# A change to a kernel

A Trainium2 kernel in raw Bass. Each change is traced through the code before it is run; then its result is given, and at the end why.

## The inputs

From the reference program:

~~~python
D_MODEL = 1024
BATCH = 1
SEQ = 256
DEPTH = 2
GRID_W = 64
RMS_EPS = 1e-6
NA_HEADS = 8
NA_HEAD_DIM = 64
NA_WIDTH = NA_HEADS * NA_HEAD_DIM
NA_KR = 8
NA_KC = 16
NA_QC = 16
NA_KCB = 2 * NA_QC
NA_NCB = GRID_W // NA_QC
FN_GROUPS = 8
FN_GROUP_DIM = 64
FN_WIDTH = FN_GROUPS * FN_GROUP_DIM
EVEN_IN = 3 * NA_WIDTH + FN_WIDTH
EVEN_MIX = NA_WIDTH + FN_WIDTH
ML_HEADS = 8
ML_QK_DIM = 64
ML_V_DIM = 128
ML_QK_WIDTH = ML_HEADS * ML_QK_DIM
ML_WIDTH = ML_HEADS * ML_V_DIM
ML_CHUNK = 64
ODD_IN = 2 * ML_QK_WIDTH + 2 * ML_WIDTH + 4 * ML_HEADS
MOE_GROUPS = 4
MOE_EXPERTS_PER_GROUP = 8
MOE_EXPERTS = MOE_GROUPS * MOE_EXPERTS_PER_GROUP
MOE_TOP_K = 2
MOE_FF = 512
MOE_BLOCK = 256
N_EVEN = (DEPTH + 1) // 2
N_ODD = DEPTH // 2
kernel_name = 'hybrid_natten_fnet_mlstm_hmoe_encoder'
_drawn_inputs = setup_inputs
def setup_inputs(seed: int = 0) -> dict:
    key = jax.random.key(seed)
    ks = jax.random.split(key, 21)
    nrm = lambda k, shape, scale: scale * jax.random.normal(k, shape, jnp.float32)
    gate_base = jnp.asarray([0.0, 3.0, 0.0, 3.0], jnp.float32)[None, :, None]
    od_gate_bias = (gate_base + nrm(ks[9], (N_ODD, 4, ML_HEADS), 0.1)).reshape(N_ODD, 4 * ML_HEADS)
    return {
        'x': nrm(ks[0], (BATCH, SEQ, D_MODEL), 1.0),
        'ev_norm': 1.0 + nrm(ks[1], (N_EVEN, D_MODEL), 0.05),
        'ev_w_in': nrm(ks[2], (N_EVEN, D_MODEL, EVEN_IN), D_MODEL ** -0.5),
        'ev_q_gain': 1.0 + nrm(ks[3], (N_EVEN, NA_HEAD_DIM), 0.05),
        'ev_k_gain': 1.0 + nrm(ks[4], (N_EVEN, NA_HEAD_DIM), 0.05),
        'ev_rel_bias': nrm(ks[5], (N_EVEN, NA_HEADS, 2 * NA_KR - 1, 2 * NA_KC - 1), 0.1),
        'ev_w_out': nrm(ks[6], (N_EVEN, EVEN_MIX, D_MODEL), EVEN_MIX ** -0.5),
        'od_norm': 1.0 + nrm(ks[7], (N_ODD, D_MODEL), 0.05),
        'od_w_in': nrm(ks[8], (N_ODD, D_MODEL, ODD_IN), D_MODEL ** -0.5),
        'od_gate_bias': od_gate_bias,
        'od_h_gain': 1.0 + nrm(ks[10], (N_ODD, ML_WIDTH), 0.05),
        'od_w_out': nrm(ks[11], (N_ODD, ML_WIDTH, D_MODEL), ML_WIDTH ** -0.5),
        'moe_norm': 1.0 + nrm(ks[12], (DEPTH, D_MODEL), 0.05),
        'moe_w_rg': nrm(ks[13], (DEPTH, D_MODEL, MOE_GROUPS), D_MODEL ** -0.5),
        'moe_b_rg': nrm(ks[14], (DEPTH, MOE_GROUPS), 0.01),
        'moe_w_re': nrm(ks[15], (DEPTH, D_MODEL, MOE_EXPERTS), D_MODEL ** -0.5),
        'moe_b_re': nrm(ks[16], (DEPTH, MOE_EXPERTS), 0.01),
        'moe_w_gate': nrm(ks[17], (DEPTH, MOE_EXPERTS, D_MODEL, MOE_FF), D_MODEL ** -0.5),
        'moe_w_up': nrm(ks[18], (DEPTH, MOE_EXPERTS, D_MODEL, MOE_FF), D_MODEL ** -0.5),
        'moe_w_down': nrm(ks[19], (DEPTH, MOE_EXPERTS, MOE_FF, D_MODEL), MOE_FF ** -0.5),
    }
def setup_inputs(seed=0):
    import zlib
    import numpy as np
    out = dict(_drawn_inputs(seed))
    spreads = {}
    factors = {}
    for name, (base, spread) in spreads.items():
        noise = np.random.default_rng([zlib.crc32(name.encode()), seed]).standard_normal(out[name].shape)
        drawn = base * np.exp(spread * noise) if base else spread * noise
        out[name] = jnp.asarray(drawn.astype(out[name].dtype))
    for name, factor in factors.items():
        out[name] = (out[name] * factor).astype(out[name].dtype)
    return out
~~~

## The kernel

This version passes the check below. Parts that the changes do not touch are left out, as marked.

~~~python
from contextlib import ExitStack
import numpy as np
import concourse.bass as bass
from concourse import mybir
P = 128
F32 = mybir.dt.float32
I32 = mybir.dt.int32
ALU = mybir.AluOpType
ACT = mybir.ActivationFunctionType
AX = mybir.AxisListType.X
ENG = mybir.EngineType
D = 1024
T = 256
TT = T // P
DC = D // P
EPS = 1e-6
GRID_W = 64
# ... lines 18 to 22 left out
REL_SIZE = REL_R * REL_C
BIAS_ROWS = 6
ML_DV = 128
VE = ML_DV + 1
# ... lines 27 to 32 stand in the diff
MAX_ROUNDS = T // CAP
DN_ROWS = FF // P
COLS = D // QUAD
SLOTS = 11
SLOT = 4096
PIECES = 3 * EXPERTS
LOOP_AT = EXPERTS // 2
STATIC = EXPERTS - 1
APART = (0, STATIC - 1)
NEG = -1e30
G_EV, G_HEADS = 0, DC
G_ROWS = 2 * DC
C_IDENT = 0
C_TRI = C_IDENT + P
C_ONES = C_TRI + P
C_SLOTID = C_ONES + P
C_RANKW = C_SLOTID + T + CAP
C_THR = C_RANKW + EXPERTS
C_COMMON = C_THR + MAX_ROUNDS
# ... lines 52 to 59 left out
def shape_constants():
    common = np.zeros((P, C_COMMON), np.float32)
    p = np.arange(P)
    common[:, C_IDENT:C_TRI] = np.eye(P)
# ... lines 64 to 70 stand in the diff
    ang = 2 * np.pi * ((t[:, None] * t[None, 0:HALF]) % T) / T
    norm = 1.0 / np.sqrt(T * 64)
    seq = np.concatenate([np.cos(ang), np.sin(ang)], axis=1) * norm
    l0[:, C0_SEQ:C0_CH] = seq.reshape(TT, P, 2 * HALF).transpose(1, 0, 2).reshape(P, -1)
    c = np.arange(64)
    ang = 2 * np.pi * ((c[:, None] * c[None, :]) % 64) / 64
    for j, m in enumerate((np.cos(ang), -np.sin(ang), np.sin(ang))):
# ... lines 78 to 97 left out
def build(nc, a, out):
    ctx = ExitStack()
    with ctx:
        def sb(name, width, dt=F32):
            return ctx.enter_context(nc.sbuf_tensor(name, [P, width], dt))
        def sem(name):
            return ctx.enter_context(nc.semaphore(name))
        mem = sb("mem", SLOTS * SLOT + AREA)
        x = sb("x", TT * D)
        g_rows = sb("g_rows", P)
# ... lines 108 to 118 stand in the diff
            return mem[:, PLACE[n] * SLOT:(PLACE[n] + 1) * SLOT]
        def carve(at, sizes):
            views, o = {}, 0
            for name, n in sizes:
# ... lines 123 to 127 left out
        x3 = x[:, :].rearrange("p (t d) -> p t d", t=TT)
        x_in = slot(6)[:, 0:TT * D].rearrange("p (t d) -> p t d", t=TT)
        def g_norm(n):
            return (g_cols[:, G_EV:G_EV + DC], g_dealt[:, 0:DC], g_dealt[:, 2 * DC:3 * DC], g_dealt[:, DC:2 * DC])[n]
        g_moe = (g_norm(1), g_norm(3))
        def xnT_of(n):
            at = area if n % 2 else slot(4) if n == 0 else slot(3)
            return at[:, 0:DC * T].rearrange("p (c t) -> p c t", c=DC)
        ident = cst[:, C_IDENT:C_TRI]
        tri = cst[:, C_TRI:C_ONES]
        ones = cst[:, C_ONES:C_SLOTID]
# ... lines 139 to 144 stand in the diff
            return psum[:, (b + 4) % 8, :]
        def xT_bank(n, p):
            return bank(p + 4 if n == 2 else p)
        n_a = 4 + 2
        n_c = 6 + 2
        ORDER_C = (0, 1, 4, 5, 2, 3)
        BANK_C = (4, 2, 4, 6, 4, 6)
# ... lines 152 to 175 left out
        s_load = {n: sem(f"loaded_{n}") for n in
# ... lines 177 to 187 left out
        s_rs = sem("inv_rms_ready")
        s_xTp = sem("xnT_in_psum")
        s_xTv = sem("xnT_copied")
# ... lines 191 to 196 stand in the diff
        s_uv = {ph: sem(f"u_copied_dve_{ph}") for ph in "AC"}
        s_qsq = sem("qk_squared")
        s_qms = sem("qk_mean_square")
# ... lines 200 to 222 left out
        once_a_layer = {n: sem(n) for n in ("logits", "gsub", "gexp", "esub", "eexp", "rank", "count")}
# ... lines 224 to 254 left out
        A = {**carve(area, [("bias", BIAS_ROWS * HEADS * GRID_W), ("st", 160)]),
# ... lines 256 to 260 left out
        C = {**carve(area, [("gtok", TT * 32), ("gw", 3 * TT * 16), ("gT", 4 * T), ("F", 2 * T), ("a", 2 * T),
                            ("nM", 2 * T), ("E", 2 * T), ("aT", 64), ("st", 160), ("parts", T), ("fold", 32)]),
             **carve(slot(9), [(f"W{h}", 3 * T) for h in range(HEADS // 2)]),
             **carve(slot(10), [(f"W{h}", 3 * T) for h in range(HEADS // 2, HEADS)]),
             **carve(slot(3), [("xnT", DC * T), ("qkT", 8 * T)]),
             **carve(slot(4), [("qk", TT * 1024), ("lcst", C1_SIZE)]),
# ... lines 267 to 271 left out
        M = {**carve(area[:, 0:DC * T], [("xT", DC * P), ("GT", TT * P), ("y", COLS), ("sg", P), ("h", P),
# ... lines 273 to 309 left out
        Ss_m = M["Ss"].rearrange("p (t e s) -> p t e s", t=TT, e=QUAD)
# ... lines 311 to 314 left out
        rk3 = M["rank"].rearrange("p (t e) -> p t e", t=TT)
# ... lines 316 to 327 left out
        def _(sp):
# ... lines 329 to 331 left out
            for j in range(n_a):
                dst = dense_slot("A", j).rearrange("p (c n) -> p c n", c=DC)
                if j == 0:
                    half = DC // 2
# ... lines 336 to 345 left out
            def expert_piece(ph, l, n):
                p, kind = divmod(n, 3)
                if n == PIECES - 1:
                    rows = a["moe_w_down"][l, p - 1].rearrange("(p r) f -> p r f", r=DN_ROWS)
                    to, half = piece_slot(ph, n).rearrange("p (r f) -> p r f", r=DN_ROWS), DN_ROWS // 2
                    sp.dma_start(to[:, 0:half], rows[:, 0:half]).then_inc(s_hd, 16)
                    sp.dma_start(to[:, half:DN_ROWS], rows[:, half:DN_ROWS]).then_inc(arrived[ph, n][0], 16)
# ... lines 353 to 431 left out
        def _(pool):
            def bcast(row, n):
                return row.rearrange("(o n) -> o n", o=1).broadcast_to([P, n])
            pool.wait_ge(s_load["x"], 16)
            pool.wait_ge(s_load["x_low"], 16)
# ... lines 437 to 440 left out
            for r in range(2):
                for k in range(BIAS_ROWS):
                    base = (k + 5 - r) * REL_C + (REL_C // 2 - (GRID_W - 1))
                    src = bass.AP(tensor=a["ev_rel_bias"].tensor, offset=base,
                                  ap=[[1, GRID_W], [REL_SIZE, HEADS], [1, GRID_W]])
                    pool.dma_start(bias_a[GRID_W * r:GRID_W * (r + 1), k], src).then_inc(s_load["bias"], 16)
            pool.wait_ge(s_load["bias"], 16 * 2 * BIAS_ROWS)
            pool.wait_ge(s_load["lc0"], 16)
# ... lines 449 to 455 stand in the diff
                pool.dma_start(route[:, l, :, GROUPS:ROUTE],
                               a["moe_w_re"][l].rearrange("(p c) n -> p c n", p=P)).then_inc(s_load["route"], 16)
                pool.dma_start(b_route[:, l * ROUTE:l * ROUTE + GROUPS],
                               bcast(a["moe_b_rg"][l], GROUPS)).then_inc(s_load["route"], 16)
                pool.dma_start(b_route[:, l * ROUTE + GROUPS:(l + 1) * ROUTE],
                               bcast(a["moe_b_re"][l], EXPERTS)).then_inc(s_load["route"], 16)
# ... lines 462 to 467 stand in the diff
                    pool.tensor_scalar(P_a[:, h % 4, t], P_a[:, h % 4, t],
                                       A["st"][:, 64 + 2 * h + t:65 + 2 * h + t], None, ALU.mult).then_inc(s_pn, 1)
            pool.wait_ge(used["B"], PIECES)
            pool.dma_start(C["lcst"], a["c_layer1"]).then_inc(s_load["lc1"], 16)
        @block.scalar
        def _(act):
            act.dma_start(g_rows[G_EV:G_EV + DC, :], a["ev_norm"].rearrange("l (c p) -> (l c) p", p=P)).then_inc(s_load["gains"], 16)
            act.dma_start(g_rows[G_HEADS:G_HEADS + DC, :], a["od_h_gain"].rearrange("l (c p) -> (l c) p", p=P)).then_inc(s_load["gains"], 16)
            act.dma_start(g_dealt[:, 0:2 * DC].rearrange("p (l c) -> p l c", l=2),
                          a["moe_norm"].rearrange("l (p c) -> p l c", c=DC)).then_inc(s_load["gmoe"], 16)
            act.dma_start(g_dealt[:, 2 * DC:3 * DC].rearrange("p (l c) -> p l c", l=1),
                          a["od_norm"].rearrange("l (p c) -> p l c", c=DC)).then_inc(s_load["gmoe"], 16)
            def norm(n):
                sq = SQ[n]
                for t in range(TT):
                    if n == 0:
                        act.wait_ge(s_load["x_low" if t else "x"], 16)
                    else:
                        act.wait_ge(s_x, TT * n - 1 + t)
                    nc.scalar.activation(sq[:, t * D:(t + 1) * D], (x3 if n else x_in)[:, t], ACT.Square,
                                         accum_out=small[:, 8 + t:9 + t]).then_inc(s_ssq, 1)
                if n % 2:
# ... lines 490 to 501 stand in the diff
            def moe(ph, l):
                s = ms[l]
                norm(2 * l + 1)
                act.wait_ge(s["gsub"], l + 1)
                nc.scalar.activation(M["st"][:, 0:8], M["st"][:, 0:8], ACT.Exp).then_inc(s["gexp"], 1)
                act.wait_ge(s["esub"], l + 1)
                nc.scalar.activation(M["st"][:, 20:22], M["st"][:, 20:22], ACT.Exp).then_inc(s["eexp"], 1)
                def copy_chunks(q):
                    act.wait_ge(s["disp"], 2 * q + 2)
                    for c in range(DC // 2):
                        nc.scalar.activation(xT_m[:, c], bank(6)[:, c * P:(c + 1) * P], ACT.Copy,
                                             scale=g_moe[l][:, c:c + 1]).then_inc(s["xT_a"], 1)
                def last_and_more():
                    act.wait_ge(s["rounds"], 1)
                    extra = act.value_load(extra_i[0:1, l:l + 1], min_val=0, max_val=EXPERTS * (MAX_ROUNDS - 1))
                    with act.Fori(0, extra + 1) as i:
                        act.wait_ge(s["more_pe"], i * 4 + 1)
                        for c in range(DC):
                            nc.scalar.activation(xT_m[:, c, 0:CAP], bank(6)[:, c * CAP:(c + 1) * CAP], ACT.Copy,
                                                 scale=g_moe[l][:, c:c + 1]).then_inc(s["more_act"], 1)
                        act.wait_ge(s["more_pe"], i * 4 + 3)
                        nc.scalar.activation(M["sg"], bank(4)[:, 0:P], ACT.Silu).then_inc(s["more_act"], 1)
                        nc.scalar.copy(M["GT"], bank(6)[:, 0:T]).then_inc(s["more_act"], 1)
                        act.wait_ge(s["more_pe"], i * 4 + 4)
                        nc.scalar.copy(M["y"], bank(5)[:, 0:COLS]).then_inc(s["more_act"], 1)
                for e in range(STATIC):
# ... lines 528 to 532 left out
                    nc.scalar.activation(M["sg"], bank(4)[:, 0:P], ACT.Silu).then_inc(s["silu"], 1)
                    act.wait_ge(s["gtp"], e + 1)
                    nc.scalar.copy(M["GT"], bank(6)[:, 0:T]).then_inc(s["gtc"], 1)
# ... lines 536 to 538 left out
                    nc.scalar.copy(M["y"], bank(5)[:, 0:COLS]).then_inc(s["y"], 1)
                act.wait_ge(s["done"], 1)
                for part in range(TT if l == 0 else 1):
                    for g in (1, 3):
# ... lines 543 to 545 left out
                        nc.scalar.copy(x_g, total_g).then_inc(s["final_a"], 1)
            norm(0)
            for k, name in enumerate(("ev_q_gain", "ev_k_gain")):
                for half in range(2):
                    act.dma_start(small[64 * half:64 * half + 64, k:k + 1],
                                  a[name].rearrange("o d -> d o")).then_inc(s_load["qkgain"], 16)
            for b in range(4):
                act.wait_ge(used["A"], b + 1)
                nc.scalar.activation(u_a[:, 0, b * 512:(b + 1) * 512], mbank(2 * b), ACT.Copy,
                                     scale=inv_rms(0)).then_inc(s_ua["A"], 1)
                if b == 0:
                    act.dma_start(A["lcst"], a["c_layer0"]).then_inc(s_load["lc0"], 16)
                if b == 1:
# ... lines 559 to 563 left out
                    nc.scalar.activation(A["st"][:, 0:32], A["st"][:, 0:32], ACT.Sqrt).then_inc(s_qrt, 1)
# ... lines 565 to 570 left out
            def copy_f1(c):
                act.wait_ge(s_f1, c + 1)
                nc.scalar.copy(AB[:, c, 0:2 * HALF], mbank(6 + c % 2)[:, 0:2 * HALF]).then_inc(s_f1c, 1)
# ... lines 574 to 592 left out
            copy_probsT(3)
            exp_scores(6)
            copy_probsT(4)
            exp_scores(7)
# ... lines 597 to 602 stand in the diff
                act.wait_ge(used["C"], j + 1)
                b = ORDER_C[j]
                src = mbank(BANK_C[j])
                if b < 2:
                    nc.scalar.activation(qk_c[:, 0, b * 512:(b + 1) * 512], src, ACT.Copy,
                                         scale=inv_rms(0)).then_inc(s_ua["C"], 1)
                elif b < 4:
                    nc.scalar.activation(ve[:, 0, 4 * (b - 2):4 * (b - 1), 0:ML_DV],
                                         src.rearrange("p (h e) -> p h e", h=4), ACT.Copy,
                                         scale=inv_rms(0)).then_inc(s_ua["C"], 1)
                else:
                    for t in range(TT):
                        nc.scalar.activation(og[:, t, (b - 4) * 512:(b - 3) * 512],
                                             mbank(BANK_C[j] + t), ACT.Sigmoid, scale=inv_rms(t)).then_inc(s_og, 1)
            copy_u(0)
            act.wait_ge(s_gab, 1)
            nc.scalar.activation(gw[:, 1], gw[:, 0], ACT.Exp, scale=-1.0).then_inc(s_gex, 1)
# ... lines 620 to 622 left out
            def decay_exp(h):
                act.wait_ge(s_dl, h + 1)
                nc.scalar.activation(W_c[h], W_c[h], ACT.Exp).then_inc(s_w, 1)
            act.wait_ge(s_em, 1)
            nc.scalar.activation(E_c, F_c, ACT.Exp).then_inc(s_eme, 1)
# ... lines 628 to 632 left out
            def forward(h):
# ... lines 634 to 636 left out
                for t in range(TT):
                    nc.scalar.activation(fw_c[:, h % 2, t], bank(0)[:, t * VE:t * VE + ML_DV], ACT.Copy,
                                         scale=C["st"][:, 4 * h + t:4 * h + t + 1]).then_inc(s_hf, 1)
# ... lines 640 to 645 left out
            def h_roots(h):
                act.wait_ge(s_hms, h + 1)
                nc.scalar.activation(h_stats(80, h), h_stats(80, h), ACT.Sqrt).then_inc(s_hrt, 1)
            def copy_hT(h):
                act.wait_ge(s_hTp, h + 1)
                nc.scalar.activation(mixT_c[:, h, :], bank(2 + h % 2)[:, 0:T], ACT.Copy,
                                     scale=g_cols[:, G_HEADS + h:G_HEADS + h + 1]).then_inc(s_hTa, 1)
# ... lines 653 to 674 left out
        def _(dve):
            V = nc.vector
            chain = [0]
            def join(n):
                chain[0] += n
                dve.wait_ge(dvc, chain[0])
            def link(ins):
                ins.then_inc(dvc, 1)
                join(1)
# ... lines 684 to 694 stand in the diff
                dve.wait_ge(s_ssq, 2 * (n + 1))
                V.tensor_scalar(small[:, 10:12], small[:, 8:10], 1.0 / D, EPS, ALU.mult, ALU.add).then_inc(s_ms, 1)
                if n % 2 == 0:
                    copy_bank(2)
                    copy_bank(3)
                dve.wait_ge(s_rt, n + 1)
                V.reciprocal(small[:, 14:16], small[:, 12:14]).then_inc(s_rs, 1)
                dve.wait_ge(s_rs, n + 1)
            def inv_rms(t):
                return small[:, 14 + t:15 + t]
            def out_proj(ph):
                q = 512 // DC
                for nb in range(2):
                    for t in range(TT):
                        dve.wait_ge(s_proj[ph], 2 * nb + t + 1)
                        dst = x3[:, t].rearrange("p (c q) -> p c q", c=DC)[:, :, nb * q:(nb + 1) * q]
                        V.tensor_tensor(dst, dst, bank(4 + 2 * nb + t).rearrange("p (q c) -> p c q", c=DC),
                                        ALU.add).then_inc(dvc, 1)
                        if nb:
                            join(3 - 2 * t)
                            dve.sem_inc(s_x, 1)
            def moe(ph, l):
# ... lines 717 to 723 stand in the diff
                    V.scalar_tensor_tensor(L3[:, t], bank(4 + t)[:, 0:ROUTE], inv_rms(t),
                                           b_route[:, l * ROUTE:(l + 1) * ROUTE], ALU.mult, ALU.add).then_inc(dvc, 1)
                join(2)
                lg = L3[:, :, 0:GROUPS]
                gm = st[:, 8:10]
# ... lines 729 to 735 stand in the diff
                g1 = w[0][:, 0:8].rearrange("p (t g) -> p t g", t=TT)
                g2 = w[1][:, 0:8].rearrange("p (t g) -> p t g", t=TT)
                for t in range(TT):
                    V.scalar_tensor_tensor(g1[:, t], lg[:, t], gm[:, t:t + 1], rankw[:, 0:GROUPS],
# ... lines 740 to 779 stand in the diff
                    for t in range(TT):
                        for k in range(QUAD):
                            e = QUAD * q + k
                            if e == STATIC:
                                continue
                            ins = V.tensor_scalar(Ss_m[:, t, k], slotid[:, 0:CAP], rk3[:, t, e:e + 1], inv_rms(t),
                                                  ALU.is_equal, ALU.mult)
                            if e in (QUAD * q + QUAD - 1, STATIC - 1):
                                ins.then_inc(s["sel"], 1)
                def select_gates(e):
                    for t in range(TT):
                        V.tensor_scalar(Gs_m[:, t], slotid[:, 0:CAP].unsqueeze(1).broadcast_to([P, QUAD, CAP]),
                                        rk3[:, t, e:e + 1], G3[:, t, e:e + 1], ALU.is_equal, ALU.mult).then_inc(s["gsel"], 1)
                def copy_chunks(q):
                    dve.wait_ge(s["disp"], 2 * q + 1)
# ... lines 795 to 806 stand in the diff
                link(V.tensor_scalar(st[:, 24:26], st[:, 20:22], 1.0, None, ALU.add))
# ... lines 808 to 819 stand in the diff
                link(V.reduce_sum(st[:, 31:32], st[:, 32:40], AX))
                V.tensor_scalar(extra_i[:, l:l + 1], st[:, 31:32], float(EXPERTS), None, ALU.mult).then_inc(s["rounds"], 1)
                def gated(src, silu, n, done):
                    dve.wait_ge(silu, n)
                    link(V.tensor_tensor(M["h"], src, M["sg"], ALU.mult))
                    V.transpose(hT_m, h_m).then_inc(done, 1)
                def last_and_more():
                    dve.wait_ge(s["rounds"], 1)
                    extra = dve.value_load(extra_i[0:1, l:l + 1], min_val=0, max_val=EXPERTS * (MAX_ROUNDS - 1))
                    with dve.Fori(0, extra + 1) as i:
# ... lines 830 to 832 left out
                        for t in range(TT):
# ... lines 834 to 836 left out
                            V.tensor_tensor(one, here, slotid[:, bass.ds(first, CAP)], ALU.is_equal).then_inc(s["more_dve"], 1)
                            dve.wait_ge(s["more_dve"], i * 8 + (3 * t + 1))
                            V.tensor_scalar(Ss_m[:, t, 0], one, inv_rms(t), None, ALU.mult).then_inc(s["more_dve"], 1)
# ... lines 840 to 842 left out
                        V.tensor_tensor(M["h"], bank(4)[:, P:2 * P], M["sg"], ALU.mult).then_inc(s["more_dve"], 1)
# ... lines 844 to 869 left out
                        dve.wait_ge(s["final_v"], 2 * (part + 1))
                        dve.wait_ge(s["final_a"], 2 * (part + 1))
                        dve.sem_inc(s_x, 1)
# ... lines 873 to 878 stand in the diff
            for b in range(4):
                dve.wait_ge(used["A"], b + 1)
                V.tensor_scalar(u_a[:, 1, b * 512:(b + 1) * 512], mbank(2 * b + 1), inv_rms(1), None,
                                ALU.mult).then_inc(s_uv["A"], 1)
                if b == 1:
                    dve.wait_ge(s_qsq, 1)
                    link(V.reduce_sum(st[:, 32:64], A["sq"].rearrange("p (g d) -> p g d", d=NA_DH), AX))
                    V.tensor_scalar(st[:, 0:32], st[:, 32:64], 1.0 / NA_DH, EPS, ALU.mult, ALU.add).then_inc(s_qms, 1)
                    dve.wait_ge(s_qrt, 1)
                    link(V.reciprocal(st[:, 32:64], st[:, 0:32]))
# ... lines 889 to 893 left out
                    dve.wait_ge(s_load["qkgain"], 64)
                if b == 2:
                    for p in range(4):
                        dve.wait_ge(s_qTp["A"], p + 1)
                        dst = qkT_a[:, 2 * p:2 * p + 2, :].rearrange("p c (r j) -> p (c r) j", j=GRID_W)
                        src = mbank(p).rearrange("p (g j) -> p g j", j=GRID_W)
# ... lines 900 to 902 left out
                        else:
                            V.tensor_scalar(dst, src, small[:, 1:2], None, ALU.mult).then_inc(s_qT["A"], 1)
            dve.wait_ge(s_biasm, 1)
            dve.wait_ge(s_xd, 2)
            def row_max(h):
# ... lines 908 to 910 left out
                for t in range(TT):
                    V.tensor_tensor(P_a[:, h % 4, t].rearrange("p (r k) -> p r k", k=GRID_W),
                                    mbank(h % 4)[:, t * T:(t + 1) * T].rearrange("p (r k) -> p r k", k=GRID_W),
                                    bias_a[:, 2 - 2 * t:6 - 2 * t, h, :], ALU.add).then_inc(dvc, 1)
# ... lines 915 to 924 left out
            def copy_f2(c):
                dve.wait_ge(s_f2, c + 1)
                src = mbank(6 + c).rearrange("p (c t) -> p c t", c=2)
                dst = mixT_a[:, HP + 2 * c:HP + 2 * c + 2]
                V.tensor_copy(dst[:, :, 0:HALF], src[:, :, 0:HALF])
                V.tensor_copy(dst[:, :, HALF:T][:, :, ::-1], src[:, :, HALF:T]).then_inc(s_f2c, 1)
# ... lines 931 to 956 left out
            def copy_u(j):
                dve.wait_ge(used["C"], j + 1)
                b = ORDER_C[j]
                src = mbank(BANK_C[j] + 1)
# ... lines 961 to 972 left out
            dve.wait_ge(s_load["gates"], 32)
            for t in range(TT):
                V.scalar_tensor_tensor(gtok[:, t], mbank(6)[:, t * 32:(t + 1) * 32], inv_rms(t), b_gates[:, :],
                                       ALU.mult, ALU.add).then_inc(dvc, 1)
            join(2)
            f4 = gtok.rearrange("p t (d k h) -> p t d k h", d=2, k=2)
            for t in range(TT):
                f = f4[:, t, :, 1, :]
                V.scalar_tensor_tensor(gw[:, 0, t], f, -1.0, f, ALU.mult, ALU.max).then_inc(dvc, 1)
                V.tensor_scalar(gw[:, 2, t], f, 0.0, None, ALU.min).then_inc(dvc, 1)
# ... lines 983 to 1018 left out
            def decay(h):
                dve.wait_ge(s_bc, h // 4 + 1)
                for o, d, stile, t0, n in SEG:
                    V.scalar_tensor_tensor(W_c[h][:, o:o + n], mbank(h % 4)[:, d * T + t0:d * T + t0 + n],
                                           aT[:, 0, d, stile, h:h + 1], mlmask[:, o:o + n], ALU.add, ALU.min).then_inc(dvc, 1)
# ... lines 1024 to 1042 left out
            def both_ways(h):
                dve.wait_ge(s_hf, 2 * (h + 1))
                for t in range(TT):
                    V.scalar_tensor_tensor(h_c[:, t, h * ML_DV:(h + 1) * ML_DV], bank(1)[:, t * VE:t * VE + ML_DV],
                                           st[:, 4 * h + 2 + t:4 * h + 3 + t], fw_c[:, h % 2, t], ALU.mult, ALU.add).then_inc(s_hb, 1)
            def h_mean_squares(h):
                dve.wait_ge(s_hsq, 2 * (h + 1))
                V.tensor_scalar(h_stats(80, h), h_stats(64, h), 1.0 / ML_DV, EPS, ALU.mult, ALU.add).then_inc(s_hms, 1)
# ... lines 1051 to 1084 left out
        def _(pe):
            def mm(out_, lhsT, rhs, start=True, stop=True):
                return nc.tensor.matmul(out_, lhsT, rhs, start=start, stop=stop)
# ... lines 1088 to 1094 left out
            def x_T(n):
                src = x3 if n else x_in
                for t in range(TT):
                    if n == 0:
                        pe.wait_ge(s_load["x_low" if t else "x"], 16)
# ... lines 1100 to 1106 left out
            def dense_block(ph, j, lhs, b0, chunk0=None, chunk_sem=s_xTv, midway=None):
                halves = ph == "A" and j == 0
                pe.wait_ge(*((s_half, 16) if halves else arrived[ph, j]))
                w = dense_slot(ph, j).rearrange("p (c n) -> p c n", c=DC)
                for t in range(TT):
                    for c in range(DC):
                        if t == 0 and chunk0 is not None:
                            pe.wait_ge(chunk_sem, chunk0 + c + 1)
                        if midway is not None and t == 0 and c == DC // 2:
                            midway()
                        if halves and t == 0 and c == DC // 2:
                            pe.wait_ge(*arrived["A", 0])
                        last = mm(bank(b0 + t), lhs[:, c, t * P:(t + 1) * P], w[:, c, :], c == 0, c == DC - 1)
                last.then_inc(used[ph], 1)
# ... lines 1121 to 1144 stand in the diff
                rank, count = bank(4)[:, 288:352], bank(5)[:, 64:96]
                mm(rank[:, 0:32], tri, m3[:, 0])
                mm(rank[:, 32:64], ones, m3[:, 0], True, False)
# ... lines 1148 to 1154 stand in the diff
                    return last
                ORDER_R = (*range(DC // 2, DC), *range(DC // 2))
                def one_half(j, w_slot, k, ready=None):
                    for r in ORDER_R:
                        if ready is not None:
                            ready(r)
                        for g in range(QUAD):
                            last = mm(bank(4)[g * CAP:(g + 1) * CAP, j * P:(j + 1) * P], xT_m[:, r, k * CAP:(k + 1) * CAP],
                                      w_slot[:, r * FF + g * P:r * FF + (g + 1) * P], r == ORDER_R[0], r == ORDER_R[-1])
                    return last
                def gate_up(g_slot, u_slot, k, ready=None):
                    for r in ORDER_R:
                        if ready is not None:
                            ready(r)
                        for g in range(QUAD):
                            w = g_slot[:, r * FF + g * P:r * FF + (g + 1) * P]
                            both = bass.AP(tensor=w.tensor, offset=w.offset,
# ... lines 1172 to 1186 left out
                def gates_T():
                    for t in range(TT):
                        last = nc.tensor.transpose(bank(6)[:, t * P:(t + 1) * P],
                                                   M["Gs"][:, t * P:(t + 1) * P], ident)
                    return last
                def combine(half_done=None):
                    for t in range(TT):
                        for g in range(QUAD):
                            last = nc.tensor.matmul(bank(g)[:, t * COLS:(t + 1) * COLS], M["GT"][g * CAP:(g + 1) * CAP, t * P:(t + 1) * P],
                                                    M["y"][g * CAP:(g + 1) * CAP, :], start=False, stop=True,
                                                    skip_group_check=True)
                        if t == 0 and half_done is not None:
# ... lines 1199 to 1207 stand in the diff
                                          [M["Ss"][:, t * P:(t + 1) * P] for t in range(TT)])
                        last.then_inc(s["disp"], 1)
                def last_and_more():
                    g_slot, u_slot, d_slot = (piece_slot(ph, 3 * LOOP_AT + kind) for kind in range(3))
                    pe.wait_ge(s["rounds"], 1)
                    extra = pe.value_load(extra_i[0:1, l:l + 1], min_val=0, max_val=EXPERTS * (MAX_ROUNDS - 1))
                    with pe.Fori(0, extra + 1) as i:
                        pe.wait_ge(s["more_dve"], i * 8 + 6)
                        for c in range(DC):
                            last = gather(bank(6)[:, c * CAP:(c + 1) * CAP], c, [Ss_m[:, t, 0] for t in range(TT)])
# ... lines 1218 to 1226 left out
                for e in range(STATIC):
# ... lines 1228 to 1248 left out
                        combine()
                    pe.wait_ge(s["gsel"], 2 * (e + 1))
                    gates_T().then_inc(s["gtp"], 1)
                    if e in APART:
# ... lines 1253 to 1258 stand in the diff
                    if k == QUAD - 1 and e + 1 != LOOP_AT:
                        gather_quad(q + 1)
                    pe.wait_ge(s["hT"], e + 1)
# ... lines 1262 to 1272 left out
            pe.wait_ge(s_load["ident"], 16)
            pe.wait_ge(s_load["gains"], 32)
            nc.tensor.transpose(mbank(3)[:, 0:G_ROWS], g_rows[0:G_ROWS, :], ident[0:G_ROWS, 0:G_ROWS]).then_inc(s_gr, 1)
# ... lines 1276 to 1279 left out
            pe.wait_ge(s_xTv, DC)
# ... lines 1281 to 1295 left out
            def seq_dft(c):
                if c == 0:
                    pe.wait_ge(s_ua["A"], 4)
                    pe.wait_ge(s_uv["A"], 4)
                    pe.wait_ge(s_load["lc0"], 16)
# ... lines 1301 to 1383 left out
                for t in range(TT):
                    out_rows(nb, t, (HP - 1,)).then_inc(s_proj["A"], 1)
            moe("B", 0)
# ... lines 1387 to 1393 stand in the diff
            last.then_inc(s_gp, 1)
            def add_gate_parts():
                pe.wait_ge(s_gpc, 1)
                for t in range(TT):
                    last = mm(mbank(6)[:, t * 32:(t + 1) * 32], C["parts"][:, t * P:(t + 1) * P], C["fold"])
                last.then_inc(s_gt, 1)
            dense_block("C", 1, xnT_of(2), 6, midway=add_gate_parts)
# ... lines 1401 to 1430 left out
            pe.wait_ge(s_load["lc1"], 16)
# ... lines 1432 to 1453 left out
            def numerators(h):
# ... lines 1455 to 1472 left out
                mm(bb[:, VE:2 * VE], w[:, T + P:2 * T], v[1]).then_inc(s_nu, 1)
# ... lines 1474 to 1542 left out
~~~

## The check

Each version is built for the chip and then run in the instruction-level simulator with its race detector on. The run must end, and the outputs must be finite and agree with the reference within bounds. A version can fail by a data race, a semaphore race, a deadlock, NaN or inf, wrong values, a read of memory that it has not written, or a refusal by the build. The simulator fills memory that was never written with NaN and refuses most reads of bytes that still belong to an earlier tile.

## Change 1, to the kernel above

~~~diff
--- before.py
+++ after.py
@@ -27,6 +27,7 @@
 GROUPS, PER_GROUP, FF = 4, 8, 512
 EXPERTS = GROUPS * PER_GROUP
 ROUTE = GROUPS + EXPERTS
+CR = P // 2
 QUAD = 4
 QUADS = EXPERTS // QUAD
 CAP = P // QUAD
@@ -64,7 +65,7 @@
     common[:, C_TRI:C_ONES] = p[:, None] < p[None, :]
     common[:, C_ONES:C_SLOTID] = 1.0
     common[:, C_SLOTID:C_RANKW] = np.arange(T + CAP)
-    common[:, C_RANKW:C_THR] = EXPERTS - np.arange(EXPERTS)
+    common[:, C_RANKW:C_THR] = (EXPERTS - np.arange(EXPERTS)) / (2 * EXPERTS)
     common[:, C_THR:C_COMMON] = CAP * np.arange(1, MAX_ROUNDS + 1) + 0.5
     l0 = np.zeros((P, C0_SIZE), np.float32)
     t = np.arange(T)
@@ -108,11 +109,11 @@
         g_cols = sb("g_cols", G_ROWS)
         g_dealt = sb("g_dealt", 3 * DC)
         cst = sb("cst", C_COMMON)
-        w_route = sb("w_route", 2 * DC * ROUTE)
+        w_route = sb("w_route", 2 * DC * ROUTE + CR - ROUTE)
         b_route = sb("b_route", 2 * ROUTE)
         w_gates = sb("w_gates", DC * 32)
         b_gates = sb("b_gates", 32)
-        small = sb("small", 128)
+        small = sb("small", 96)
         extra_i = sb("items_i", 8, I32)
         psum = ctx.enter_context(nc.psum_tensor("psum", [P, 8, 512], F32))
         def slot(n):
@@ -139,6 +140,7 @@
         slotid = cst[:, C_SLOTID:C_RANKW]
         rankw = cst[:, C_RANKW:C_THR]
         thr = cst[:, C_THR:C_COMMON]
+        fold_r = small[:, 40:40 + ROUTE]
         def bank(b):
             return psum[:, b, :]
         def mbank(b):
@@ -191,6 +193,10 @@
         s_xTa = sem("xnT_copied_act")
         dvc = sem("dve_chain")
         s_out = sem("out_stored")
+        s_rw = sem("route_weights_scaled")
+        s_fr = sem("route_fold_ready")
+        s_lp = sem("logit_parts_in_psum")
+        s_lpc = sem("logit_parts_copied")
         s_free = sem("slot_seen_free")
         s_biasm = sem("bias_masked")
         s_ua = {ph: sem(f"u_copied_act_{ph}") for ph in "AC"}
@@ -449,7 +455,8 @@
             every = A["bias"].rearrange("p (n k) -> p n k", k=GRID_W)
             pool.tensor_tensor(every, every, namask.unsqueeze(1).broadcast_to([P, BIAS_ROWS * HEADS, GRID_W]),
                                ALU.add).then_inc(s_biasm, 1)
-            route = w_route[:, :].rearrange("p (l c n) -> p l c n", l=2, c=DC)
+            route = w_route[:, 0:2 * DC * ROUTE].rearrange("p (l c n) -> p l c n", l=2, c=DC)
+            pool.memset(w_route[:, 2 * DC * ROUTE:], 0.0).then_inc(s_rw, 1)
             for l in range(2):
                 pool.dma_start(route[:, l, :, 0:GROUPS],
                                a["moe_w_rg"][l].rearrange("(p c) n -> p c n", p=P)).then_inc(s_load["route"], 16)
@@ -462,6 +469,11 @@
             pool.dma_start(w_gates[:, :].rearrange("p (c n) -> p c n", c=DC),
                            a["od_w_in"][0, :, 3072:3104].rearrange("(p c) n -> p c n", p=P)).then_inc(s_load["gates"], 16)
             pool.dma_start(b_gates[:, :], bcast(a["od_gate_bias"][0], 32)).then_inc(s_load["gates"], 16)
+            pool.wait_ge(s_load["route"], 128)
+            pool.wait_ge(s_load["gmoe"], 32)
+            each = w_route[:, 0:2 * DC * ROUTE].rearrange("p (k n) -> p k n", n=ROUTE)
+            pool.tensor_tensor(each, each, g_dealt[:, 0:2 * DC].unsqueeze(2).broadcast_to([P, 2 * DC, ROUTE]),
+                               ALU.mult).then_inc(s_rw, 1)
             for h in range(HEADS):
                 pool.wait_ge(s_rl, h + 1)
                 for t in range(TT):
@@ -490,12 +502,12 @@
                     act.wait_ge(s_load["gmoe"], 32)
                     for p in (2, 3):
                         act.wait_ge(s_xTp, 4 * n + p + 1)
-                        for k in range(2):
-                            c = 2 * p + k
-                            nc.scalar.activation(xnT_of(n)[:, c, :], bank(p)[:, k * T:(k + 1) * T], ACT.Copy,
-                                                 scale=g_norm(n)[:, c:c + 1]).then_inc(s_xTa, 1)
+                        nc.scalar.copy(xnT_of(n)[:, 2 * p:2 * p + 2, :],
+                                       bank(p).rearrange("p (c t) -> p c t", c=2)).then_inc(s_xTa, 1)
                 act.wait_ge(s_ms, n + 1)
                 nc.scalar.activation(small[:, 12:14], small[:, 10:12], ACT.Sqrt).then_inc(s_rt, 1)
+                if n % 2:
+                    nc.scalar.activation(small[:, 81:82], ones[:, 0:1], ACT.Exp)
                 act.wait_ge(s_rs, n + 1)
             def inv_rms(t):
                 return small[:, 14 + t:15 + t]
@@ -597,6 +609,8 @@
             copy_probsT(5)
             copy_probsT(6)
             copy_probsT(7)
+            act.wait_ge(s_load["cst"], 16)
+            nc.scalar.activation(small[:, 80:81], ones[:, 0:1], ACT.Sqrt)
             moe("B", 0)
             norm(2)
             def copy_u(j):
@@ -684,11 +698,15 @@
             def norm(n):
                 def copy_bank(p):
                     dve.wait_ge(s_xTp, 4 * n + p + 1)
+                    if n % 2:
+                        V.tensor_copy(xnT_of(n)[:, 2 * p:2 * p + 2, :],
+                                      bank(p).rearrange("p (c t) -> p c t", c=2)).then_inc(s_xTv, 1)
+                        return
                     for k in range(2):
                         c = 2 * p + k
                         V.tensor_scalar(xnT_of(n)[:, c, :], xT_bank(n, p)[:, k * T:(k + 1) * T], g_norm(n)[:, c:c + 1],
                                         None, ALU.mult).then_inc(s_xTv, 1)
-                if n:
+                if n == 2:
                     dve.wait_ge(s_load["gmoe"], 32)
                 copy_bank(0)
                 copy_bank(1)
@@ -717,7 +735,10 @@
                 s = ms[l]
                 st = M["st"]
                 norm(2 * l + 1)
+                dve.wait_ge(s_lp, l + 1)
+                V.tensor_copy(M["Ss"], bank(6)[:, 0:T]).then_inc(s_lpc, 1)
                 dve.wait_ge(s_load["route"], 128)
+                dve.wait_ge(s_load["gmoe"], 32)
                 dve.wait_ge(s_load["cst"], 16)
                 dve.wait_ge(s["logits"], l + 1)
                 for t in range(TT):
@@ -729,7 +750,6 @@
                 link(V.reduce_max(gm, lg, AX))
                 gmb = gm.unsqueeze(2).broadcast_to([P, TT, GROUPS])
                 ge = st[:, 0:8].rearrange("p (t g) -> p t g", t=TT)
-                V.tensor_tensor(ge, lg, gmb, ALU.subtract).then_inc(s["gsub"], 1)
                 w = [M["work"][:, j * 64:(j + 1) * 64] for j in range(8)]
                 w4 = [v.rearrange("p (t g e) -> p t g e", t=TT, g=GROUPS) for v in w]
                 w3 = [v.rearrange("p (t e) -> p t e", t=TT) for v in w]
@@ -740,40 +760,39 @@
                                            ALU.is_equal, ALU.mult).then_inc(dvc, 1)
                 join(2)
                 link(V.reduce_max(st[:, 10:12], g1, AX))
-                for t in range(TT):
-                    V.tensor_scalar(g2[:, t], g1[:, t], st[:, 10 + t:11 + t], NEG, ALU.is_lt, ALU.mult).then_inc(dvc, 1)
-                join(2)
+                link(V.tensor_tensor(g2, g1, st[:, 10:12].unsqueeze(2).broadcast_to([P, TT, GROUPS]), ALU.is_lt))
                 for t in range(TT):
                     le = L3[:, t, GROUPS:ROUTE].rearrange("p (g e) -> p g e", g=GROUPS)
-                    V.tensor_tensor(w4[2][:, t], le, g2[:, t].unsqueeze(2).broadcast_to([P, GROUPS, PER_GROUP]),
-                                    ALU.add).then_inc(dvc, 1)
+                    V.scalar_tensor_tensor(w4[2][:, t], g2[:, t].unsqueeze(2).broadcast_to([P, GROUPS, PER_GROUP]), NEG, le,
+                                           ALU.mult, ALU.add).then_inc(dvc, 1)
                 join(2)
                 oh = [M["oh"][:, j * 64:(j + 1) * 64].rearrange("p (t e) -> p t e", t=TT) for j in range(2)]
                 m3 = M["mask"].rearrange("p (t e) -> p t e", t=TT)
-                def top(src, vmax):
-                    link(V.reduce_max(vmax, src, AX))
-                    for t in range(TT):
-                        V.scalar_tensor_tensor(w3[4][:, t], src[:, t], vmax[:, t:t + 1], rankw,
-                                               ALU.is_equal, ALU.mult).then_inc(dvc, 1)
-                    join(2)
-                    link(V.reduce_max(st[:, 12:14], w3[4], AX))
-                def one_hot(j):
-                    for t in range(TT):
-                        V.tensor_scalar(oh[j][:, t], w3[4][:, t], st[:, 12 + t:13 + t], None,
-                                        ALU.is_equal).then_inc(dvc, 1)
-                top(w3[2], st[:, 16:18])
-                one_hot(0)
+                best = [M["work"][:, 8 * j:8 * j + 8] for j in range(4)]
+                for t in range(TT):
+                    V.max(best[t], w3[2][:, t]).then_inc(dvc, 1)
                 join(2)
-                link(V.scalar_tensor_tensor(w3[5], oh[0], NEG, w3[2], ALU.mult, ALU.add))
-                top(w3[5], st[:, 18:20])
-                for t in range(TT):
-                    V.scalar_tensor_tensor(m3[:, t], w3[4][:, t], st[:, 12 + t:13 + t], oh[0][:, t],
-                                           ALU.is_equal, ALU.add).then_inc(s["mask"], 1)
-                one_hot(1)
-                V.tensor_tensor(st[:, 20:22], st[:, 18:20], st[:, 16:18], ALU.subtract).then_inc(s["esub"], 1)
+                for t in range(TT):
+                    V.scalar_tensor_tensor(w3[4][:, t], w3[2][:, t], best[t][:, 1:2], rankw,
+                                           ALU.is_ge, ALU.mult).then_inc(dvc, 1)
+                join(2)
+                for t in range(TT):
+                    V.scalar_tensor_tensor(w3[5][:, t], w3[2][:, t], best[t][:, 0:1], w3[4][:, t],
+                                           ALU.is_equal, ALU.add).then_inc(dvc, 1)
+                join(2)
+                for t in range(TT):
+                    V.max(best[2 + t], w3[5][:, t]).then_inc(dvc, 1)
+                join(2)
+                key = M["work"][:, 16:32].rearrange("p (t k) -> p t k", t=TT)
+                V.tensor_tensor(m3, w3[5], key[:, :, 1:2].broadcast_to([P, TT, EXPERTS]), ALU.is_ge).then_inc(s["mask"], 2)
+                for j in range(2):
+                    V.tensor_tensor(oh[j], w3[5], key[:, :, j:j + 1].broadcast_to([P, TT, EXPERTS]), ALU.is_equal).then_inc(dvc, 1)
                 join(2)
                 dve.wait_ge(s["mask"], 2)
                 link(V.tensor_scalar(w3[6], m3, 1e4, -1e4, ALU.mult, ALU.add))
+                V.tensor_tensor(ge, lg, gmb, ALU.subtract).then_inc(s["gsub"], 1)
+                value = M["work"][:, 0:16].rearrange("p (t k) -> p t k", t=TT)
+                V.tensor_tensor(st[:, 20:22].unsqueeze(2), value[:, :, 1:2], value[:, :, 0:1], ALU.subtract).then_inc(s["esub"], 1)
                 dve.wait_ge(s["rank"], l + 1)
                 link(V.tensor_tensor(rk3, bank(4)[:, 288:352].rearrange("p (t e) -> p t e", t=TT), w3[6], ALU.add))
                 def select(q):
@@ -795,12 +814,10 @@
                     for c in range(DC // 2, DC):
                         V.tensor_scalar(xT_m[:, c], bank(7)[:, c % 4 * P:(c % 4 + 1) * P],
                                         g_moe[l][:, c:c + 1], None, ALU.mult).then_inc(s["xT_v"], 1)
-                both = M["Ss"].rearrange("p (t e s) -> p t e s", t=TT, e=QUAD)
-                link(V.tensor_tensor(both, slotid[:, 0:CAP].unsqueeze(1).unsqueeze(1).broadcast_to([P, TT, QUAD, CAP]),
-                                     rk3[:, :, 0:QUAD].unsqueeze(3).broadcast_to([P, TT, QUAD, CAP]), ALU.is_equal))
-                halves = M["Ss"].rearrange("p (t n) -> p t n", t=TT)
-                V.tensor_tensor(halves, halves, small[:, 14:16].unsqueeze(2).broadcast_to([P, TT, P]),
-                                ALU.mult).then_inc(s["sel"], 2)
+                for t in range(TT):
+                    link(V.tensor_tensor(Ss_m[:, t], slotid[:, 0:CAP].unsqueeze(1).broadcast_to([P, QUAD, CAP]),
+                                         rk3[:, t, 0:QUAD].unsqueeze(2).broadcast_to([P, QUAD, CAP]), ALU.is_equal))
+                    V.tensor_scalar(Ss_m[:, t], Ss_m[:, t], inv_rms(t), None, ALU.mult).then_inc(s["sel"], 1)
                 dve.wait_ge(s["gexp"], l + 1)
                 link(V.reduce_sum(st[:, 22:24], ge, AX))
                 dve.wait_ge(s["eexp"], l + 1)
@@ -808,12 +825,12 @@
                 link(V.tensor_tensor(st[:, 24:26], st[:, 24:26], st[:, 22:24], ALU.mult))
                 link(V.reciprocal(st[:, 26:28], st[:, 24:26]))
                 link(V.tensor_tensor(st[:, 28:30], st[:, 26:28], st[:, 20:22], ALU.mult))
+                copy_chunks(0)
                 V.tensor_tensor(w3[6], oh[0], st[:, 26:28].unsqueeze(2).broadcast_to([P, TT, EXPERTS]), ALU.mult).then_inc(dvc, 1)
                 V.tensor_tensor(w3[7], oh[1], st[:, 28:30].unsqueeze(2).broadcast_to([P, TT, EXPERTS]), ALU.mult).then_inc(dvc, 1)
                 join(2)
                 link(V.tensor_tensor(G3, w3[6], w3[7], ALU.add))
                 select_gates(0)
-                copy_chunks(0)
                 dve.wait_ge(s["count"], l + 1)
                 link(V.reduce_max(st[:, 30:31], bank(5)[:, 64:96], AX))
                 link(V.tensor_tensor(st[:, 32:40], thr, st[:, 30:31].broadcast_to([P, MAX_ROUNDS]), ALU.is_lt))
@@ -873,6 +890,8 @@
             V.memset(mixT_a[:, 0:2, :], 0.0).then_inc(s_warm, 1)
             dve.wait_ge(s_gr, 1)
             V.tensor_copy(g_cols[:, :], mbank(3)[:, 0:G_ROWS]).then_inc(s_gc, 1)
+            dve.wait_ge(s_load["ident"], 16)
+            V.tensor_tensor(fold_r, ident[:, 0:ROUTE], ident[:, CR:CR + ROUTE], ALU.add).then_inc(s_fr, 1)
             dve.wait_ge(s_gc, 1)
             norm(0)
             st = A["st"]
@@ -1121,24 +1140,28 @@
             def moe(ph, l):
                 s = ms[l]
                 x_T(2 * l + 1)
-                pe.wait_ge(s_load["route"], 128)
-                route = w_route[:, :].rearrange("p (l c n) -> p l c n", l=2, c=DC)
+                pe.wait_ge(s_rw, 2)
+                pe.wait_ge(s_fr, 1)
                 for c in range(DC):
-                    if c < DC // 2:
-                        pe.wait_ge(s_xTv, (l + 1) * DC + l * DC // 2 + c + 1)
-                    else:
-                        pe.wait_ge(s_xTa, l * DC // 2 + c - DC // 2 + 1)
-                    for t in range(TT):
-                        last = mm(bank(4 + t)[:, 0:ROUTE], xnT_of(1)[:, c, t * P:(t + 1) * P],
-                                  route[:, l, c, :], c == 0, c == DC - 1)
+                    if c == DC // 2 or c == DC // 2 + 2:
+                        pe.wait_ge(s_xTa, 2 * l + c // 2 - 1)
+                    elif c % 2 == 0:
+                        pe.wait_ge(s_xTv, l * (DC + 2) + DC + c // 2 + 1)
+                    o = c % 2 * CR
+                    w = w_route[:, (l * DC + c) * ROUTE:(l * DC + c) * ROUTE + CR]
+                    last = mm(bank(6)[o:o + CR, 0:T], w, xnT_of(1)[:, c, :], c < 2, c >= DC - 2)
+                last.then_inc(s_lp, 1)
+                pe.wait_ge(s_lpc, l + 1)
+                for t in range(TT):
+                    last = mm(bank(4 + t)[:, 0:ROUTE], M["Ss"][:, t * P:(t + 1) * P], fold_r)
                 last.then_inc(s["logits"], 1)
                 def x_to_sum(g):
                     return mm(bank(g).rearrange("p (t q c) -> p t q c", t=TT, c=DC), ident, x_by_rows(g))
                 def half_to_sum(g, t):
                     return nc.tensor.matmul(bank(g)[:, t * COLS:(t + 1) * COLS].rearrange("p (q c) -> p q c", c=DC), ident,
                                             x_by_rows(g)[:, t], start=t == 0, stop=True, skip_group_check=True)
-                for g in range(QUAD - 1):
-                    x_to_sum(g)
+                x_to_sum(0)
+                half_to_sum(QUAD - 1, 0)
                 pe.wait_ge(s_load["cst"], 16)
                 pe.wait_ge(s["mask"], 2)
                 m3 = M["mask"].rearrange("p (t e) -> p t e", t=TT)
@@ -1148,7 +1171,6 @@
                 mm(rank[:, 32:64], tri, m3[:, 1], False, True).then_inc(s["rank"], 1)
                 mm(count, ones, m3[:, 0], True, False)
                 mm(count, ones, m3[:, 1], False, True).then_inc(s["count"], 1)
-                half_to_sum(QUAD - 1, 0)
                 def gather(out_, c, rhs):
                     for t in range(TT):
                         last = mm(out_, x3[:, t, c * P:(c + 1) * P], rhs[t], t == 0, t == TT - 1)
@@ -1199,9 +1221,21 @@
                             last.then_inc(half_done, 1)
                     return last
                 def gather_quad(q):
+                    if q == 0:
+                        for half in (1, 0):
+                            for t in range(TT):
+                                if half:
+                                    pe.wait_ge(s["sel"], t + 1)
+                                for c in range(4):
+                                    last = nc.tensor.matmul(bank(6 + half)[:, c * P:(c + 1) * P],
+                                                            x3[:, t, (4 * half + c) * P:(4 * half + c + 1) * P],
+                                                            M["Ss"][:, t * P:(t + 1) * P], start=t == 0 and c == 0, stop=True,
+                                                            skip_group_check=True)
+                            last.then_inc(s["disp"], 1)
+                        return
                     pe.wait_ge(s["sel"], 2 * (q + 1))
                     for half in (1, 0):
-                        if half == 0 and q:
+                        if half == 0:
                             pe.wait_ge(s["gtc"], QUAD * q)
                         for c in range(4 * half, 4 * half + 4):
                             last = gather(bank(6 + half)[:, c % 4 * P:(c % 4 + 1) * P], c,
@@ -1253,6 +1287,8 @@
                         pe.wait_ge(*arrived[ph, n + 1])
                         one_half(1, piece_slot(ph, n + 1), k).then_inc(used[ph], 1)
                     if e == 0:
+                        for g in range(1, QUAD - 1):
+                            x_to_sum(g)
                         half_to_sum(QUAD - 1, 1).then_inc(s["more_slots"], 1)
                     if e == STATIC - 1:
                         keep_going()
@@ -1387,7 +1423,7 @@
             x_T(2)
             pe.wait_ge(s_load["gates"], 32)
             wg = w_gates[:, :].rearrange("p (c n) -> p c n", c=DC)
-            dense_block("C", 0, xnT_of(2), 0, DC + DC // 2)
+            dense_block("C", 0, xnT_of(2), 0, DC + 2)
             for c in range(DC):
                 o = c % 4 * 32
                 last = mm(mbank(7)[o:o + 32, 0:T], wg[:, c, :], xnT_of(2)[:, c, :], c < 4, c >= 4)
~~~

### Trace

1. The hunks, in order.
 - Constants: `CR` = 64; `rankw` becomes (32-i)/64.
 - Allocations: `w_route` 576→604 columns, `small` 128→96; `fold_r` = `small[:, 40:76]`; four new semaphores.
 - Pool: memset of `w_route[:, 576:604]`, then in-place scaling of the router weights by the MoE gains (`s_rw`).
 - ACT `norm`: one plain copy per bank on odd n, `s_xTa` +2 per odd norm; dummy `Exp` into `small[:, 81]`, dummy `Sqrt` into `small[:, 80]`.
 - DVE `norm`: odd n copies a bank at a time, `s_xTv` +2.
 - DVE `moe`: bank 6→`M["Ss"]` (`s_lpc`); new top-2 in `M["work"]`; `gsub` later; `sel` per t; `copy_chunks(0)` earlier. `fold_r` is built at the start.
 - PE: logits in halves in bank 6, folded into banks 4/5; sums of x reordered; `gather_quad(0)` rewritten; `e == 0` takes `x_to_sum(1)` and `(2)`; block C counts from `DC + 2`.

2. Space and bounds. `w_route` grows 28 columns and `small` loses 32, so the total falls by 4 columns. Printed uses of `small` end at 81. The widest router read is l=1, c=7: start 15·36 = 540, end 604, exactly the buffer. Other uses of `small` are in left-out lines.

3. Who writes the 64 columns of each weight slice? Columns 0:576 come from the route DMAs. Two layers times four transfers times 16 is 128, and Pool waits `s_load["route"], 128` and `s_load["gmoe"], 32` before the multiply. The tail is memset. PE waits `s_rw, 2`, one increment from each Pool instruction, so the full value includes both. Gains are indexed k = l·8+c with d = 8p+c, the same dealing as the `"(p c) n -> p c n"` weights. For layer 0, c=7 the extra 28 columns are layer 1's weights, finite by then. No unwritten byte is read.

4. Counts on the transposed copies. `s_xTv`: norm 0 gives 8, norm 1 gives 2 (10), norm 2 gives 8 (18), norm 3 gives 2 (20). PE at l=0 waits 9 at c=0 and 10 at c=2; at l=1, `l * (DC + 2) + DC + c // 2 + 1` gives 19 and 20. Block C waits 10+c+1 = 11..18. `s_xTa`: l=0 waits 1 at c=4 and 2 at c=6; l=1 waits 3 and 4. Each increment covers two chunks, so an odd c needs no wait. All counts meet.

5. The split accumulation. c=0 starts partitions 0:64 of bank 6, c=1 starts 64:128. Does the second start wipe the first? The Trainium skill's PSUM page says `first_mm` clears the bank only on the quadrants written; these are quadrants 0-1 and 2-3, so they are independent. c=6 and c=7 stop. Rows 36:64 and 100:128 hold surplus products, finite. `fold_r` is `ident[:, 0:36] + ident[:, 64:100]`, zero on those rows, so the second product is the sum of both halves, token on the output partition. `fold_r` is written after the `ident` wait, and PE waits `s_fr`.

6. `M["Ss"]` may share bytes with `xnT_of(1)`: the printed line carves M's first views over `area[:, 0:DC * T]`, and the line that places `Ss` is left out. Does DVE overwrite it while PE reads? DVE waits `s_lp, l + 1`, attached to the last of the eight matmuls; matmuls complete in program order, so every read of `xnT` is over, and those reads had waited for both copiers. PE then waits `s_lpc` before reading `Ss` and before reusing bank 6. DVE rewrites `Ss` for dispatch only after `s["logits"]`, on the last folding matmul. ACT's square ended before `s_ssq`, which DVE also waited for. Ordered.

7. Top-2. `best[0]` (work 0:8) lies on `g1`, whose last reader is the linked `g2`. `w3[2]` (128:192), `w3[4]` (256:320) and `w3[5]` (320:384) are clear of `best` (0:32). `g2` is 0 or 1, times -1e30, plus the logits: chosen groups keep their values. `w3[4]` holds a rank in 1/64..1/2 for every value at or above the second; `w3[5]` adds 1 to the top. Sorting these distinct keys gives the top two, lowest index first on ties, as before. `mask` gets 2 at once, which matches `pe.wait_ge(s["mask"], 2)`; `st[:, 20:22]` is second minus first. Each read of a DVE result is behind a `link` or `join`.

8. The later `gsub`. `ge` reads `lg` and `gm` (`st[:, 8:10]`); the printed code writes neither in between. ACT waits `gsub` then `esub`, and DVE issues them in that order. DVE next waits `rank`, which PE supplies after `mask`, not needing ACT. No cycle.

9. `gather_quad(0)`. `sel` reaches 1 after t=0 and 2 after t=1. PE reads `Ss` columns 0:128 after 1 while DVE writes 128:256; disjoint. In bank 7 only t=0, c=0 has start: that clears the bank's bits, c=1..3 overwrite, and t=1 adds. Could c=1 add to old contents? The cleared bits forbid it. Bank 6 follows the same way, after `s_lpc`. `disp` rises twice as before.

10. `copy_chunks(0)` earlier. It waits `disp` 1, which needs only `sel`, already issued. The count in bank 5 is now read later: could the down projection overwrite it first? That projection needs `hT`, which DVE makes in `gated`, after the `reduce_max` over `bank(5)[:, 64:96]`. `gates_T` still waits `gsel`; DVE reaches it with the given `disp`. Safe. The exact place of the first `gather_quad` call is left out.

11. Sums of x. `x_to_sum(0)` and `half_to_sum(QUAD - 1, 0)` write banks 0 and 3 after their copies were waited for. `x_to_sum(1)` and `(2)` now start banks 1 and 2 in trip e=0. Would they erase a combine? Every combine needs `GT`, fed by `gates_T`; the printed `combine()` stands ahead of `gates_T` for e, so it serves e-1, and e=0 has no earlier expert. Its guard is left out. Trip 0's own result can be combined only after `y`, behind the `e == 0` block's neighbours in trip 1. The sums stand before the adds.

12. ACT dummies. The `Sqrt` waits `s_load["cst"]` before reading `ones`, and both `Exp` dummies come later on the same in-order engine. Their outputs, columns 80 and 81, have no printed reader. DVE's dropped `gmoe` wait in odd norms is harmless, as no gain is read there; `moe` waits 32 before `g_moe` is used.

13. Weighing. No fault was found: the counts agree, rewrites are behind waits, and the values are algebraically the old ones with different rounding. The riskiest access is the DVE write of `M["Ss"]` into storage that may hold `xnT`, closed by `dve.wait_ge(s_lp, l + 1)`. Remaining doubt rests on unprinted users of `small`. The forecast is that the version passes.

Verdict before the run: it passes the check (chance of passing: 86 in 100).

### Result

The version passed the check. It also gave the right result on a Trainium2 chip.

## Why change 1 passed

A near version was refused by the build:

~~~text
AssertionError: ran out of SBUF while allocating tensor items_i (dt.int32[128, 8]); need 32B, have 0B (base=229344, top=229344)
  line 1576, in kernel: build(nc, args, out)
  line 117, in build: extra_i = sb("items_i", 8, I32)
  line 103, in sb: return ctx.enter_context(nc.sbuf_tensor(name, [P, width], dt))
~~~

From that version to this one:

~~~diff
--- before.py
+++ after.py
@@ -114,5 +114,5 @@
         w_gates = sb("w_gates", DC * 32)
         b_gates = sb("b_gates", 32)
-        small = sb("small", 128)
+        small = sb("small", 96)
         extra_i = sb("items_i", 8, I32)
         psum = ctx.enter_context(nc.psum_tensor("psum", [P, 8, 512], F32))
@@ -508,5 +508,5 @@
                 nc.scalar.activation(small[:, 12:14], small[:, 10:12], ACT.Sqrt).then_inc(s_rt, 1)
                 if n % 2:
-                    nc.scalar.activation(small[:, 101:102], ones[:, 0:1], ACT.Exp)
+                    nc.scalar.activation(small[:, 81:82], ones[:, 0:1], ACT.Exp)
                 act.wait_ge(s_rs, n + 1)
             def inv_rms(t):
@@ -611,5 +611,5 @@
             copy_probsT(7)
             act.wait_ge(s_load["cst"], 16)
-            nc.scalar.activation(small[:, 100:101], ones[:, 0:1], ACT.Sqrt)
+            nc.scalar.activation(small[:, 80:81], ones[:, 0:1], ACT.Sqrt)
             moe("B", 0)
             norm(2)
~~~

The tightest place is SBUF space. Two lines of the change act on it: `w_route` grows by `CR - ROUTE` = 64 - 36 = 28 columns, 112 bytes a partition, and `small` falls from 128 to 96 columns, 128 bytes.

The near version kept `small = sb("small", 128)`. Its message puts the base exactly at the top, 229344, when `extra_i` asks for 32 bytes: "have 0B". The kernel before the change reached 229216 there, so 128 bytes were left, 96 of them over after `extra_i`. A growth of 112 does not fit in 96.

With `small = sb("small", 96)` the base is 229216, `extra_i` ends at 229248 and 96 bytes remain. The deciding rule comes from the message: the allocations must end at or below its top.

The cut then limits columns. `fold_r` ends at column 75. The dummy activations wrote `small[:, 100:101]` and `small[:, 101:102]`, outside a 96-column tensor; the passing version moves them to `small[:, 80:81]` and `small[:, 81:82]`. A version with the cut but the old columns was not run. The new counts, the split accumulation and the reuse of `M["Ss"]` behind `s_lp` also hold.

The trace in hindsight. The forecast was right. Step 2 decided it: "the total falls by 4 columns" (+28 - 32), enough beside a kernel that already built, though it never said how little room was left.

Step 10 is false where it says "The count in bank 5 is now read later": before and after the change, `copy_chunks(0)` and `select_gates(0)` both stand ahead of `dve.wait_ge(s["count"], l + 1)`; only their mutual order changed. In step 7, the read of `m3` into `w3[6]` is also behind `dve.wait_ge(s["mask"], 2)`, which orders it as well.

The doubt over unprinted users of `small` is settled for this check by the run. Steps 6, 10 and 11 leaned in part on left-out lines: the carving of M, the first `gather_quad` call and the guard of `combine()`.

To carry over. When a change widens one SBUF tensor and narrows another in a nearly full kernel, sum the bytes against the remaining headroom and check every column index into the narrowed tensor.
